# A change to a kernel

A Trainium2 kernel in Tile. Each change is traced through the code before it is run; then its result is given, and at the end why.

## The inputs

From the reference program:

~~~python
D_MODEL = 1024
BATCH = 1
SEQ = 128
DEPTH = 2
DEC_BATCH = 1
DEC_SEQ = 512
PAST_LEN = 128
GRID_W = 64
N_HEADS = 8
N_KV_HEADS = 2
HEAD_DIM = 64
GQ = N_HEADS // N_KV_HEADS
ATTN_W = N_HEADS * HEAD_DIM
KV_W = N_KV_HEADS * HEAD_DIM
WINDOW = 128
BLOCK = 128
ROPE_BASE = 10000.0
ROPE_PAIRS = HEAD_DIM // 4
LRU_W = 512
LRU_BLOCKS = 8
LRU_BW = LRU_W // LRU_BLOCKS
LRU_C = 8.0
CONV_W = 4
CONV_LEFT = 2
S5_W = 512
S5_GROUP_CH = 16
S5_GROUPS = S5_W // S5_GROUP_CH
S5_N = 64
D_FF = 2816
N_MOD = 9
RMS_EPS = 1e-6
NEG_INF = -1e30
IN_SPLITS = (ATTN_W, ATTN_W + KV_W, ATTN_W + 2 * KV_W, ATTN_W + 2 * KV_W + LRU_W,
             ATTN_W + 2 * KV_W + 2 * LRU_W, ATTN_W + 2 * KV_W + 2 * LRU_W + S5_W)
IN_COLS = IN_SPLITS[-1] + 3 * D_MODEL
kernel_name = "hybrid_lru_s5_swa_diffusion_step"
F32 = jnp.float32
~~~

The reference program's inputs, by name, type and shape:

~~~text
x_prompt: float32 [1, 128, 1024]
x_sample: float32 [1, 512, 1024]
c: float32 [1, 1024]
cache_k: float32 [1, 2, 128, 2, 64]
cache_v: float32 [1, 2, 128, 2, 64]
state_lru: float32 [1, 2, 2, 512]
state_ssm: float32 [1, 2, 2, 2, 32, 64]
c_ctx: float32 [1024]
w_mod: float32 [2, 1024, 9216]
b_mod: float32 [2, 9216]
g_pre: float32 [2, 3, 1024]
g_post: float32 [2, 3, 1024]
w_ffn_gate: float32 [2, 2, 1024, 2816]
w_ffn_up: float32 [2, 2, 1024, 2816]
w_ffn_down: float32 [2, 2, 2816, 1024]
w_in: float32 [2, 1024, 5376]
w_conv: float32 [2, 4, 512]
b_conv: float32 [2, 512]
w_lru_a: float32 [2, 2, 8, 64, 64]
b_lru_a: float32 [2, 2, 512]
w_lru_x: float32 [2, 2, 8, 64, 64]
b_lru_x: float32 [2, 2, 512]
lru_lambda: float32 [2, 2, 512]
s5_lambda_re: float32 [2, 2, 32, 64]
s5_lambda_im: float32 [2, 2, 32, 64]
s5_log_step: float32 [2, 2, 32]
s5_b_re: float32 [2, 2, 32, 64, 16]
s5_b_im: float32 [2, 2, 32, 64, 16]
s5_c_re: float32 [2, 2, 32, 16, 64]
s5_c_im: float32 [2, 2, 32, 16, 64]
s5_d: float32 [2, 512]
w_glu: float32 [2, 512, 2048]
attn_sink: float32 [2, 8]
w_o_lru: float32 [2, 512, 1024]
w_o_attn: float32 [2, 512, 1024]
w_out: float32 [2, 1024, 1024]
~~~

## The kernel

This version passes the check below. Parts that the changes do not touch are left out, as marked.

~~~python
import math
from contextlib import ExitStack
import numpy as np
import concourse.bass as bass
import concourse.tile as tile
from concourse import mybir
F32 = mybir.dt.float32
F32R = mybir.dt.float32r
BF16 = mybir.dt.bfloat16
AF = mybir.ActivationFunctionType
ALU = mybir.AluOpType
AX = mybir.AxisListType
P = 128
D = 1024
KC = 8
L = 2
T = 640
NT = 5
FF = 2816
NJ = 22
PHASES = {(0, 0): (11, 11), (0, 1): (8, 6, 8), (1, 0): (6, 8, 8), (1, 1): (6, 8, 8)}
PAIRED = ((1, 0), (1, 1))
TH = 320
TA = 384
TB = 256
EPS = 1e-6
class Builder:
    def __init__(self, ctx, tc, A, O, dbg=None, stop=None):
        self.tc, self.nc, self.A, self.O = tc, tc.nc, A, O
        self.dbg, self.stop = dbg, stop
        pool = lambda name, bufs, space=None: ctx.enter_context(
            tc.tile_pool(name=name, bufs=bufs, space=space) if space else tc.tile_pool(name=name, bufs=bufs))
        self.cp = pool("cp", 1)
        self.pp = pool("pp", 22)
        self.wp = pool("wp", 7)
        self.big = pool("big", 1)
        self.xp = pool("xp", 2)
        self.rawp = pool("rawp", 2)
        self.hlp = pool("hlp", 6)
        self.tmp = pool("tmp", 3)
        self.bg = pool("bg", 2)
        self.sm = pool("sm", 4)
        self.psm = pool("psm", 8, bass.MemoryType.PSUM)
        self.dr = pool("dr", 1, bass.MemoryType.DRAM)
        self.uid = 0
    def nm(self, s):
        self.uid += 1
        return f"{s}_{self.uid}"
    def P_(self, dt=F32, shape=None):
        return self.pp.tile(shape or [P, T], dt, tag="P", name=self.nm("P"))
    def W_(self):
        return self.wp.tile([P, 2560], F32, tag="W", name=self.nm("W"))
    def S_(self, n=1, dt=F32):
        return self.sm.tile([P, n], dt, tag=f"s{n}", name=self.nm("s"))
    def mm(self):
        return self.psm.tile([P, 512], F32, tag="mm", name=self.nm("mm"))
    def tr(self):
        return self.mm()
    def slab(self, src, after=()):
        nc = self.nc
        raw = self.rawp.tile([P, 1024], F32, tag="raw", name=self.nm("raw"))
        self.last_slab = nc.sync.dma_start(raw, src)
        out = []
        with ExitStack() as st:
            for x in after:
                st.enter_context(self.tc.issue_after(x.ins))
            for i in range(2):
                out.append(self.parts(raw[:, i * 512:(i + 1) * 512]))
        return out
    def parts(self, src):
        if self.spare:
            hi, lo = self.spare.pop(0)
        else:
            hi = self.hlp.tile([P, 512], F32R, tag="whi", name=self.nm("whi"))
            lo = self.hlp.tile([P, 512], F32R, tag="wlo", name=self.nm("wlo"))
        self.split(hi, lo, src)
        return hi, lo
    def mm3(self, ps, whi, wlo, ahi, alo, first, last):
        nc = self.nc
        nc.tensor.matmul(ps, whi, ahi, start=first, stop=False)
        nc.tensor.matmul(ps, whi, alo, start=False, stop=False)
        nc.tensor.matmul(ps, wlo, ahi, start=False, stop=last)
    def split(self, hi, lo, src, scale=None):
        nc = self.nc
        if scale is None:
            nc.scalar.copy(hi, src)
            return nc.vector.tensor_tensor(lo, src, hi.bitcast(F32), ALU.subtract)
        else:
            nc.scalar.mul(hi, src, scale)
            nc.vector.scalar_tensor_tensor(out=lo, in0=src, scalar=scale, in1=hi.bitcast(F32),
                                           op0=ALU.mult, op1=ALU.subtract)
    def silu_rows(self):
        nc = self.nc
        w = self.cp.tile([P, 2, 1024], F32, name="srows")
        for ci, name in enumerate(("c_ctx", "c")):
            for h in range(2):
# ... lines 97 to 99 left out
                t = self.tmp.tile([P, 512], F32, tag="tmp", name=self.nm("tmp"))
# ... lines 101 to 104 left out
    def mod_init(self):
        nc = self.nc
        self.mod = {}
        for l in range(L):
            b = self.cp.tile([P, 72], F32, name=f"bmod{l}")
            nc.sync.dma_start(b, self.A["b_mod"][l])
            gp = self.cp.tile([P, 24], F32, name=f"gpre{l}")
            nc.sync.dma_start(gp, self.A["g_pre"][l])
            gq = self.cp.tile([P, 24], F32, name=f"gpost{l}")
            nc.sync.dma_start(gq, self.A["g_post"][l])
            m = self.cp.tile([P, 2, 72], F32, name=f"mod{l}")
            self.mod[l] = dict(b=b, gpre=gp, gpost=gq, mm=m, m=[m[:, c] for c in range(2)])
    def first_norm(self):
        nc, A, v = self.nc, self.A, self.nc.vector
# ... lines 119 to 121 left out
        xs = [self.xp.tile([P, 1024], F32, tag="x", name=self.nm("x")) for _ in range(2)] + \
            [self.bg.tile([P, 1024], F32, tag="bg", name=self.nm("x")) for _ in range(2)] + \
            [wa[:, 1024:2048]]
        hT = self.new_hT()
        mods, slabs = [], []
        def load_x(t):
            nc.sync.dma_start(xs[t], A["x_all"][t])
        def load_mod():
            i = len(mods)
            if i % 4 < 2:
                w = self.W_()[:, :2048]
            elif i % 4 == 2:
                self.wbig = self.big.tile([P, 5120], F32, tag="big", name=self.nm("wmod"))
                w = self.wbig[:, :2048]
            else:
                w = self.wbig[:, 2048:4096]
            nc.sync.dma_start(w, A["w_mod0"][i])
            mods.append(w.rearrange("p (k c) -> p k c", k=KC))
        def load_slab():
            i = len(slabs)
            slabs.append(self.slab(A["w_up" if i == 1 else "w_gate"][0, 0, i // 2]))
# ... lines 143 to 145 left out
        sc = self.sm.tile([P, 2, 8, 2], F32, tag="sc", name="sc", bufs=1)
# ... lines 147 to 151 left out
        scb = self.tmp.tile([P, 8, 2, 16], F32, tag="tmp", name="scb")
        v.tensor_copy(scb, sc[:, 1].unsqueeze(3).to_broadcast([P, 8, 2, 16]))
        def take(t):
            x = xs[t]
            ss = self.S_()
            nc.scalar.activation(junk, x, AF.Square, scale=1.0 / 32.0, accum_out=ss)
            v.tensor_scalar(x, x, self.rstd(ss), None, ALU.mult)
            for q in range(2):
                ps = self.tr()
                for i in range(4):
                    nc.tensor.transpose(ps[:, i * P:(i + 1) * P], x[:, (4 * q + i) * P:(4 * q + i + 1) * P], self.ident)
                for i in range(4):
                    (nc.scalar.copy if i % 2 else v.tensor_copy)(xT[4 * q + i][:, t * P:(t + 1) * P], ps[:, i * P:(i + 1) * P])
        def block(kb):
# ... lines 166 to 171 left out
            r = self.tmp.tile([P, 512], F32, tag="tmp", name=self.nm("r"))
# ... lines 173 to 189 left out
            else:
                v.tensor_tensor(lo, xT[kb], hi.bitcast(F32), ALU.subtract)
        def product(kb):
            for (y, (c0, n)), ps in acc.items():
                whi, wlo = slabs[y][kb // 4]
                cs = slice(kb % 4 * P, kb % 4 * P + P)
                self.mm3(ps[:, :n], whi[:, cs], wlo[:, cs], hT[kb][0][:, c0:c0 + n], hT[kb][1][:, c0:c0 + n],
                         kb == 0, kb == KC - 1)
# ... lines 198 to 208 left out
    FP = (2, 4, 6)
    ORDER = "x3 s x4 c w s w s w w w w w w".split()
    def mod_tile(self, l, col, rows):
        nc = self.nc
        w = self.bg.tile([P, 1024], F32, tag="bg", name=self.nm("wmod"))
        nc.sync.dma_start(w, self.A["w_mod"][l, col])
        m = self.mod[l]["mm"][:, :, col]
        for c in range(2):
            jk = self.tmp.tile([P, 1024], BF16, tag="tmp", name=self.nm("junk"))
            nc.vector.scalar_tensor_tensor(out=jk, in0=w, scalar=1.0, in1=rows[:, c], op0=ALU.mult, op1=ALU.mult,
                                           accum_out=m[:, c:c + 1])
        nc.vector.tensor_tensor(m, m, self.mod[l]["b"][:, col:col + 1].to_broadcast([P, 2]), ALU.add)
    def rows(self, pg, f, pn):
        nc, v = self.nc, self.nc.vector
        s = self.tmp.tile([P, 512], F32, tag="tmp", name=self.nm("rows"))[:, :16]
# ... lines 224 to 228 left out
        if pn:
            l, ph = pn
            a = self.sm.tile([P, 2, 8], F32, tag="acol", name=self.nm("acol"), bufs=2)
# ... lines 232 to 236 left out
        ps = self.tr()
        nc.tensor.transpose(ps[:16, :P], s, self.ident)
        g = self.tmp.tile([32, P], F32, tag="tmp", name=self.nm("grow"))
        nc.scalar.copy(g[:16], ps[:16, :P])
        d = self.dr.tile([2, 1024], F32, tag=self.nm("gd"), name=self.nm("gd"))
# ... lines 242 to 249 left out
    def rstd(self, ss, ss2=None):
        nc = self.nc
        ms = self.S_()
        if ss2 is None:
            nc.vector.tensor_scalar(ms, ss, EPS, None, ALU.add)
        else:
            nc.vector.tensor_scalar(ms, ss, ss2, EPS, ALU.add, ALU.add)
        rs = self.S_()
        self.last_n = nc.gpsimd.tensor_tensor(rs, ms, self.mhalf, ALU.pow)
        return rs
    def prenorm(self, t, x, R, hT):
        nc, v = self.nc, self.nc.vector
        n = self.bg.tile([P, 1024], F32, tag="bg", name=self.nm("n"))
# ... lines 263 to 265 left out
        self.norm = (v.tensor_scalar(n, x, rs, None, ALU.mult), sq)
        def turn():
            self.turn(t, n, R, hT)
# ... lines 269 to 297 left out
    PIECES = {0: [(0, 128, 0, 0)], 1: [(0, 128, 0, 128)], 2: [(0, 64, 0, 256), (64, 64, 1, 0)],
              3: [(0, 128, 1, 64)], 4: [(0, 128, 1, 192)]}
    def combine(self, hT, hs, half, cs):
        nc, v, g = self.nc, self.nc.vector, self.nc.gpsimd
        T = {k: (z[:, 0, :, cs], z[:, 1, :, cs]) for k, z in hT.t.items()}
# ... lines 303 to 307 left out
        tl = lambda: self.tmp.tile([P, 512], F32, tag="tmp", name=self.nm("tc"))[:, :4 * n].rearrange("p (k t) -> p k t", k=4)
        f = lambda x: x.bitcast(F32)
        t1, u = tl(), tl()
        v.tensor_tensor(t1, f(T["B11"][0]), h12, ALU.subtract)
        v.tensor_tensor(t1, t1, f(T["B11"][1]), ALU.add)
# ... lines 313 to 315 left out
        g.tensor_tensor(t1, u, f(T["B21"][0]), ALU.subtract)
        g.tensor_tensor(t1, t1, f(T["B21"][1]), ALU.subtract)
# ... lines 318 to 320 left out
        return self.split(*T["T4"], t1)
    def flush(self):
        late, self.late = self.late, []
        for f in late:
            f()
    def new_hT(self, paired=False):
        class H(list):
            pass
        if paired:
            h = H()
            h.t = {k: self.wp.tile([P, 2, 4, TH], F32R, tag="W", name=self.nm("h" + k))
                   for k in ("B11", "B21", "T1", "T3", "T2", "B22", "T4")}
        else:
            q = [[self.wp.tile([P, 4, T], F32R, tag="W", name=self.nm("h")) for _ in range(2)] for _ in range(2)]
            h = H((q[0][k // 4][:, k % 4], q[1][k // 4][:, k % 4]) for k in range(KC))
            h.raw = q
        h.paired = paired
        return h
    def load_x(self, t, src):
        x = self.xp.tile([P, 1024], F32, tag="x", name=self.nm("x"))
        with self.tc.issue_after(self.last_slab.ins):
            self.nc.sync.dma_start(x, src)
        return x
    def post_half(self, t, nh, ps, part, R, add):
        nc, v = self.nc, self.nc.vector
        p = part[t][nh]
        g = R["G"][0 if t == 0 else 1][nh]
        ss = self.sm.tile([P, 1], F32, tag="ss", name=self.nm("ss"), bufs=12)
        if add:
            v.tensor_tensor(p, p, ps, ALU.add)
        f = p if add else ps
        nc.scalar.activation(ps if add else p, f, AF.Square, scale=1.0 / 32.0, accum_out=ss)
        v.tensor_tensor(p, f, g, ALU.mult)
        return ss
# ... lines 355 to 372 left out
    def ffn(self, l, i, hT, ph, nxt, last, first=None):
        nc, A = self.nc, self.A
        phases = PHASES[l, i]
        part = None
        dram = len(phases) > 2
        hidden = self.paired(l, i, hT) if hT.paired else self.plain(l, i, hT, first)
        it = iter(self.down_halves(l, i))
        for ch, n in enumerate(phases):
            hid = [next(hidden) for _ in range(n)]
            final = ch == len(phases) - 1
            if not dram and not final:
                part = self.new_part()
            if final:
                next(hidden, None)
                hTn = None if last else self.new_hT(nxt[1] != 1 and (nxt[0], nxt[1] // 2) in PAIRED)
                sst = [[None, None] for _ in range(NT)]
            for nh in range(2):
                ps = [self.mm() for _ in range(NT)]
                STG = self.stage(self.STG[0], hTn) if (final and nh == 1) else 0
                for jj in range(n - STG):
                    if last and final and nh == 0 and jj == 1:
                        w = self.W_()
                        self.xpre = [self.xp.tile([P, 1024], F32, tag="x", name=self.nm("x")) for _ in range(2)] + \
                            [self.bg.tile([P, 1024], F32, tag="bg", name=self.nm("x")) for _ in range(2)] + [w[:, :1024]]
                        for t in range(NT):
                            nc.sync.dma_start(self.xpre[t], self.xsrc[t])
                    if dram and final and nh == 0 and jj == 0:
                        part = self.new_part()
                        for t in range(NT):
                            nc.gpsimd.dma_start(part[t].whole, self.pd[t])
                    if final and nh == 0 and jj == 3:
                        R = self.rows((l, ph), 0.5, None if last else nxt)
                    whi, wlo = next(it)
                    for t in range(NT):
                        ts = slice(t * P, (t + 1) * P)
                        self.mm3(ps[t], hid[jj][0][:, ts], hid[jj][1][:, ts], whi, wlo, jj == 0, jj == n - 1)
                rest = self.rest(it, STG, hTn if final else None)
                for t in range(NT):
                    ts = slice(t * P, (t + 1) * P)
                    for r, (whi, wlo) in enumerate(rest):
                        jj = n - STG + r
                        self.mm3(ps[t], hid[jj][0][:, ts], hid[jj][1][:, ts], whi, wlo, jj == 0, jj == n - 1)
                    if final:
                        sst[t][nh] = self.post_half(t, nh, ps[t], part, R, True)
                        if nh == 1:
                            self.post(t, part[t], sst[t], R, hTn, last)
                    elif dram:
                        self.put(t, nh, ps[t], ch)
                    else:
                        nc.scalar.copy(part[t][nh], ps[t])
        return None if last else hTn
    def put(self, t, nh, ps, ch):
        nc = self.nc
        k = (5 * nh + t) % 4
        o = (self.xp if k % 2 else self.bg).tile([P, 512], F32, tag="x" if k % 2 else "bg", name=self.nm("put"))
        nc.scalar.copy(o, ps)
        d = self.pd[t][:, nh * 512:nh * 512 + 512]
        if ch:
            nc.gpsimd.dma_start(d, o, accum_op=ALU.add)
        else:
            nc.gpsimd.dma_start(d, o)
    def plain(self, l, i, hT, first):
        nc, A = self.nc, self.A
        ahead = None
        for j in range(NJ):
# ... lines 438 to 444 left out
            for h in self.HALF:
                c0, n = h
                if j == 0 and first:
                    pg, pu = first[1].pop((0, h)), first[1].pop((1, h))
                    if c0 == 0:
                        ahead = w, first[1].pop((2, h))
                else:
                    if ahead and j:
                        pg, ahead = ahead[1], None
                    else:
                        pg = self.gemm_fm(wg, range(KC), hT, n, c0)
                    pu = self.gemm_fm(wu, range(KC), hT, n, c0)
                    if j == 0 and c0 == 0:
                        self.flush()
                        w = self.slab(A["w_gate"][l, i, 1], self.norm)
                        ahead = w, self.gemm_fm(w, range(KC), hT, n, c0)
                t = self.tmp.tile([P, 512], F32, tag="tmp", name=self.nm("tmp"))[:, :n]
                nc.scalar.activation(t, pg[:, :n], AF.Tanh, scale=0.5)
                nc.vector.scalar_tensor_tensor(out=t, in0=t, scalar=1.0, in1=pg[:, :n], op0=ALU.add, op1=ALU.mult)
                nc.vector.scalar_tensor_tensor(out=t, in0=t, scalar=0.5, in1=pu[:, :n], op0=ALU.mult, op1=ALU.mult)
                self.prod = self.split(hh[:, c0:c0 + n], hl[:, c0:c0 + n], t)
            self.background(2 * j + 1)
            yield hh, hl
    def paired(self, l, i, hT):
        nc, A, v = self.nc, self.A, self.nc.vector
        big = self.big.tile([P, 5120], F32, tag="big", name=self.nm("raw2"))
        sets = [[big[:, o:o + 1024], big[:, o + 1024:o + 2048], big[:, o + 2048:o + 2560]] for o in (0, 2560)]
        N = NJ // 2
        todo = [(jp, m) for jp in range(N) for m in range(2)]
        k = [0]
        def opened(jp, m, extra=False):
            if extra:
                st = [self.rawp.tile([P, 1024], F32, tag="raw", name=self.nm("raw")) for _ in range(2)] + \
                    [self.P_(shape=[P, 512])]
            else:
                st = sets[k[0] % 2]
                k[0] += 1
            g = self.seven(A["w_pair"][l - 1, i, m, jp], st, hT.t, [self.P_(), self.P_()])
            return g, next(g)
        ahead = {}
        for jp in range(N):
            hid = [(self.P_(F32R), self.P_(F32R)) for _ in range(2)]
            for m in range(2):
                self.background(4 * jp + 2 * m)
                if jp == 0 and m == 0:
                    for x in range(2):
                        ahead[0, x] = opened(0, x)
                    self.flush()
                    with ExitStack() as es:
                        for x in self.norm:
                            es.enter_context(self.tc.issue_after(x.ins))
                        ahead[1, 0] = opened(1, 0, True)
                g, out = ahead.pop((jp, m), None) or opened(jp, m)
                for done in g:
                    for f, h in done:
                        z = out[f][:, h * TH:(h + 1) * TH]
                        if m == 0:
                            t = self.tmp.tile([P, 512], F32, tag="tmp", name=self.nm("tmp"))[:, :TH]
                            nc.scalar.activation(t, z, AF.Tanh, scale=-0.5 if f else 0.5)
                            v.scalar_tensor_tensor(out=z, in0=t, scalar=1.0, in1=z, op0=ALU.add, op1=ALU.mult)
                        else:
                            y = gate[f][:, h * TH:(h + 1) * TH]
                            v.scalar_tensor_tensor(out=z, in0=z, scalar=0.5, in1=y, op0=ALU.mult, op1=ALU.mult)
                            self.prod = self.split(*(x[:, h * TH:(h + 1) * TH] for x in hid[f]), z)
                if m == 0:
                    gate = out
                self.background(4 * jp + 2 * m + 1)
            del g, out
            yield hid[0]
            yield hid[1]
    def seven(self, src, st, T, out):
        nc, v, g = self.nc, self.nc.vector, self.nc.gpsimd
        x, y, s = st
        nc.sync.dma_start(x, src[:, :1024])
        self.last_slab = nc.sync.dma_start(y, src[:, 1024:])
        a11, a12, a21, a22 = x[:, :512], x[:, 512:], y[:, :512], y[:, 512:]
        add = lambda o, a, b: g.tensor_tensor(o, a, b, ALU.add)
        o = [[z[:, h * TH:(h + 1) * TH] for h in range(2)] for z in out]
        def product(ps, a, b, more=False):
            whi, wlo = self.parts(a)
            for k in range(4):
                cs = slice(k * P, (k + 1) * P)
                for e, (w, z) in enumerate(((whi, 0), (whi, 1), (wlo, 0))):
                    nc.tensor.matmul(ps[:, :TH], w[:, cs], T[b][:, z, k], start=not more and k == e == 0,
                                     stop=k == 3 and e == 2, skip_group_check=more)
        add(s, a21, a22)
        add(a21, a21, a11)
        pa, pb = self.mm(), self.mm()
        product(pa, a11, "B11")
        nc.scalar.copy(o[0][0], pa[:, :TH])
        add(a11, s, a11)
        product(pb, a12, "B21")
        v.tensor_tensor(o[0][0], o[0][0], pb[:, :TH], ALU.add)
        add(a12, a11, a12)
        yield out
        yield [(0, 0)]
        pe, pf = self.mm(), self.mm()
        product(pe, s, "T1")
        nc.scalar.copy(o[1][1], pe[:, :TH])
        product(pf, a21, "T3")
        v.tensor_tensor(o[1][1], o[1][1], pf[:, :TH], ALU.add)
        product(pa, a11, "T2", True)
        nc.scalar.copy(o[0][1], pa[:, :TH])
        nc.scalar.copy(o[1][0], pa[:, :TH])
        v.tensor_tensor(o[1][1], o[1][1], pa[:, :TH], ALU.add)
        yield [(1, 1)]
        product(pe, a12, "B22", True)
        v.tensor_tensor(o[0][1], o[0][1], pe[:, :TH], ALU.add)
        yield [(0, 1)]
        product(pf, a22, "T4", True)
        v.tensor_tensor(o[1][0], o[1][0], pf[:, :TH], ALU.add)
        yield [(1, 0)]
    def stage(self, n, hT):
        return n - 1 if hT is not None and hT.paired else n
    def rest(self, it, n, hT=None):
        if n:
            if hT is not None and hT.paired:
                self.spare = [tuple(self.P_(F32R, [P, 512]) for _ in range(2)) for _ in range(n - 6)]
            else:
                w = self.wp.tile([P, 5, 512], F32R, tag="W", name=self.nm("wr"))
                self.spare = [(w[:, 2 * i], w[:, 2 * i + 1]) for i in range(n - 6)]
        return [next(it) for _ in range(n)]
    def down_halves(self, l, i):
        for s in range(NJ):
            for h in self.slab(self.A["w_down"][l, i, s]):
                yield h
    def new_part(self):
        class H(list):
            pass
        b = self.big.tile([P, 5120], F32, tag="big", name=self.nm("part"))
        out = []
        for t in range(NT):
            p = H(b[:, (2 * t + h) * 512:(2 * t + h + 1) * 512] for h in range(2))
            p.whole = b[:, 1024 * t:1024 * t + 1024]
            out.append(p)
        return out
    def background(self, slot):
        for f in self.bgq.pop(slot, ()):
            f()
    def held(self, f):
        with self.tc.issue_after(self.prod.ins), self.tc.issue_after(self.last_slab.ins):
            f()
    def plan(self, s5, mods, first):
        q = {}
        for k, f in s5:
            q.setdefault(k, []).append(f)
        n = len(mods)
        free = [j for j in range(first, NJ)]
        for i, f in enumerate(mods):
            j = free[i * len(free) // n]
            f = lambda f=f: self.held(f)
            q.setdefault(2 * j + 1, []).append(f)
        if not hasattr(self, "srows"):
            q.setdefault(2 * first + 1, []).insert(0, lambda: self.held(self.silu_rows))
        self.bgq = q
    def cmul(self, ore, oim, ar, ai, br, bi, t1, t2, neg_im=False, eng=None):
        v = eng or self.nc.vector
        v.tensor_tensor(t1, ar, br, ALU.mult)
        v.tensor_tensor(t2, ai, bi, ALU.mult)
        v.tensor_tensor(ore, t1, t2, ALU.subtract)
        v.tensor_tensor(t1, ar, bi, ALU.mult)
        v.tensor_tensor(t2, ai, br, ALU.mult)
        if neg_im:
            v.scalar_tensor_tensor(out=oim, in0=t1, scalar=-1.0, in1=t2, op0=ALU.mult, op1=ALU.subtract)
        else:
            v.tensor_tensor(oim, t1, t2, ALU.add)
    def s5_prep(self, l):
        nc, A = self.nc, self.A
        v = nc.vector
        st = {}
        rec = self.cp.tile([P, 3, 32], F32, name=f"rec{l}")
        self.rec[l] = rec
        B = {}
        def alloc():
            big = self.big.tile([P, 5120], F32, tag="big", name=self.nm("s5p"))
# ... lines 620 to 708 left out
        def b2():
# ... lines 710 to 716 left out
            dd = self.tmp.tile([P, 8], F32, tag="tmp", name=self.nm("dd"))
            nc.sync.dma_start(dd, A["s5_d"][l])
            for q in range(4):
# ... lines 720 to 723 left out
                nc.gpsimd.dma_start(self.kd[l].rearrange("g c (j d) -> c g j d", d=16)[:, 8 * q:8 * q + 8, 7], k0[r])
        def asm():
            kt = self.ktd[l].rearrange("i (g d c) x -> d (i g) c x", g=4, d=2)
            nc.sync.dma_start(self.kd[l][:, :, 128:240], kt[0][:, :, 0:112])
            nc.sync.dma_start(self.kd[l][:, :, 0:112], kt[1][:, :, 16:128])
# ... lines 729 to 742 left out
        def finish(i):
# ... lines 744 to 755 left out
            for h in range(2):
                ps = self.tr()
                for k in range(4):
                    g, ri = 2 * h + k // 2, k % 2
                    nc.tensor.transpose(ps[:, k * P:(k + 1) * P], m1[:, g, ri], self.ident)
                nc.scalar.copy(mf[:, h * 512:(h + 1) * 512], ps)
            nc.gpsimd.dma_start(self.m1d[l][i], mf)
        def toep():
            for r in range(8):
                nc.sync.dma_start(self.m3d[l][r * 16:(r + 1) * 16],
                                  self.kd[l][:, :, r * 16:r * 16 + P].rearrange("g c x -> c g x"))
        bd = [lambda i=i: build(i) for i in range(8)]
        fn = [lambda i=i: finish(i) for i in range(8)]
        def a_():
            with self.tc.issue_after(self.turned.ins) if self.turned else ExitStack():
                a()
        s = self.SLOTS[l]
        return [(s[0], a_), (s[1], b1), (s[2], bd[0])] + \
            [x for i in range(7) for x in ((s[3 + i], fn[i]), (s[3 + i] + 1, bd[i + 1]))] + \
            [(s[10], fn[7]), (21, b2), (23, asm), (25, toep)]
    SLOTS = ((1, 3, 4, 7, 9, 11, 13, 15, 17, 19, 21), (1, 3, 5, 6, 8, 10, 12, 14, 16, 18, 20))
    def gemm_fm(self, w, kcs, act, n, c0):
        ps = self.mm()
        for x, kc in enumerate(kcs):
            whi, wlo = w[x // 4]
            cs = slice((x % 4) * P, (x % 4 + 1) * P)
            self.mm3(ps[:, :n], whi[:, cs], wlo[:, cs], act[kc][0][:, c0:c0 + n], act[kc][1][:, c0:c0 + n],
                     x == 0, x == len(kcs) - 1)
        return ps
    HALF = ((0, TA), (TA, TB))
    STG = (8, 7)
    def mixer(self, l, hT):
        nc, A, v = self.nc, self.A, self.nc.vector
        H = []
# ... lines 790 to 793 left out
        for _ in side:
            pass
        del qk, side
        scan = self.s5_scan(l, *H)
        lo_out = []
# ... lines 799 to 803 left out
        for _ in scan:
# ... lines 805 to 809 left out
        for _ in s5:
# ... lines 811 to 817 left out
        for nh in range(2):
            ps = [self.mm() for _ in range(NT)]
            STG = self.STG[1] if nh else 0
            for kc in range(KC - STG):
                if nh == 0 and kc == 2:
                    R = self.rows((l, 1), 1.0, (l, 2))
# ... lines 824 to 837 left out
    def s5_front(self, l, hT, H):
        nc = self.nc
        ws = [self.slab(self.A["w_in_fm"][l, 0])]
        for m in range(4):
            ut = self.bg.tile([P, 8, 80], F32, tag="bg", name=self.nm("ut"))
# ... lines 843 to 852 left out
        U = self.load_u()
        h, states = self.s5_states(l, U)
        H.extend(h)
        for _ in range(self.US):
            yield
        yield from states
    def load_u(self):
        U = self.W_().rearrange("p (g k) -> p g k", k=80)
        uv = self.ud.rearrange("(g c) (r k) -> r c g k", c=16, r=8)
        for r in range(8):
            self.nc.sync.dma_start(U[r * 16:(r + 1) * 16], uv[r])
        return U
    def dump(self, name, hl):
        if self.dbg_on(name):
            for i, (h, lo) in enumerate(hl):
                t = self.P_()
                self.nc.vector.tensor_tensor(t, h.bitcast(F32), lo.bitcast(F32), ALU.add)
                self.nc.gpsimd.dma_start(self.O["dbg_" + name][i * P:(i + 1) * P, :], t)
    def merge(self, l, hT, br, wname, act, acc, side=()):
        nc, A, v = self.nc, self.A, self.nc.vector
        stt = lambda o, a, s, b, o0, o1: v.scalar_tensor_tensor(out=o, in0=a, scalar=s, in1=b, op0=o0, op1=o1)
        glu = br == 1
        out = []
        wo = None
        for j in range(8):
            for x in side:
                next(x, None)
            wg = self.slab(A["w_in_fm"][l, 12 + 8 * br + j])
            if glu or j % 2 == 0:
                wo = self.slab(A[wname][l, j if glu else j // 2])
            if glu:
                hl = (self.P_(F32R), self.P_(F32R))
                out.append(hl)
            for c0, n in self.HALF:
                cs = slice(c0, c0 + n)
                pg = self.gemm_fm(wg, range(KC), hT, n, c0)
                tg = self.tmp.tile([P, 512], F32, tag="tmp", name=self.nm("tmp"))[:, :n]
                nc.scalar.activation(tg, pg[:, :n], AF.Tanh, scale=0.5)
                if not glu:
                    po = self.gemm_fm(wo[j % 2:j % 2 + 1], range(4), act, n, c0)
                    if br == 2:
                        stt(acc[j][:, cs], tg, 1.0, po[:, :n], ALU.add, ALU.mult)
                    else:
                        stt(tg, tg, 1.0, po[:, :n], ALU.add, ALU.mult)
                        v.tensor_tensor(acc[j][:, cs], acc[j][:, cs], tg, ALU.add)
                else:
                    pz = self.gemm_fm(wo[:1], range(4), act, n, c0)
                    pb = self.gemm_fm(wo[1:], range(4), act, n, c0)
                    tz = self.tmp.tile([P, 512], F32, tag="tmp", name=self.nm("tmp"))[:, :n]
                    nc.scalar.activation(tz, pb[:, :n], AF.Tanh, scale=0.5)
                    stt(tz, tz, 1.0, pz[:, :n], ALU.add, ALU.mult)
                    stt(tz, tg, 1.0, tz, ALU.add, ALU.mult)
                    stt(tz, tz, 0.5, acc[j][:, cs], ALU.mult, ALU.add)
                    self.split(hl[0][:, cs], hl[1][:, cs], tz, 0.5)
        return out
    def gelu2(self, x, n):
        nc, v = self.nc, self.nc.vector
        t = self.tmp.tile([P, 512], F32, tag="tmp", name=self.nm("tmp"))[:, :n]
        nc.scalar.activation(t, x, AF.Square, scale=math.sqrt(0.044715))
        v.scalar_tensor_tensor(out=t, in0=t, scalar=1.0, in1=x, op0=ALU.add, op1=ALU.mult)
        nc.scalar.activation(t, t, AF.Tanh, scale=math.sqrt(2.0 / math.pi))
        v.scalar_tensor_tensor(out=t, in0=t, scalar=1.0, in1=x, op0=ALU.add, op1=ALU.mult)
        return t
    def lru(self, l, hT, out):
        nc, A, v = self.nc, self.A, self.nc.vector
        lp = self.sm.tile([P, 52], F32, tag="lp", name=self.nm("lp"), bufs=1)
        nc.gpsimd.dma_start(lp, A["lru_prm"][l])
        lv = lp[:, 20:52].rearrange("p (d k m) -> p d k m", d=2, k=4)
        s = self.sm.tile([P, 8, 8], F32, tag="lrus", name=self.nm("lrus"), bufs=1)
# ... lines 922 to 937 left out
        hb = self.sm.tile([P, 2, 2, 4], F32, tag="hb", name=self.nm("hb"), bufs=1)
# ... lines 939 to 942 left out
        def conv(m):
# ... lines 944 to 949 left out
            xc = self.bg.tile([P, 1024], F32, tag="bg", name=self.nm("xc"))[:, :T]
# ... lines 951 to 963 left out
            xs = [self.xp.tile([P, 1024], F32R, tag="x", name=self.nm("xs"))[:, :T], self.P_(F32R)]
            self.split(*xs, xc)
            wls[m] = (whi, wlo), xs, xc
        def scan(m):
# ... lines 968 to 997 left out
            sts[m] = y
        def gate(m):
            y = sts.pop(m)
            w = self.slab(A["w_in_fm"][l, 8 + m])
            hl = (self.P_(F32R), self.P_(F32R))
            out.append(hl)
            for c0, n in self.HALF:
                ps = self.gemm_fm(w, range(KC), hT, n, c0)
                t = self.gelu2(ps[:, :n], n)
                v.scalar_tensor_tensor(out=t, in0=t, scalar=0.5, in1=y[:, c0:c0 + n], op0=ALU.mult, op1=ALU.mult)
                self.split(hl[0][:, c0:c0 + n], hl[1][:, c0:c0 + n], t)
# ... lines 1009 to 1016 left out
    def s5_states(self, l, U):
        nc, A, v = self.nc, self.A, self.nc.vector
        H = self.big.tile([P, 5120], F32, tag="big", name=self.nm("H")).rearrange("p (r g k) -> p r g k", r=2, g=32)
        fin = self.sm.tile([P, 2, 32], F32, tag="fin", name=self.nm("fin"), bufs=1)
        ini = self.sm.tile([P, 2, 32], F32, tag="ini", name=self.nm("ini"), bufs=1)
        nc.gpsimd.dma_start(ini, A["s5_init"][l])
        def gen():
            for i in range(8):
                m1 = self.bg.tile([P, 4, 2, P], F32, tag="bg", name=self.nm("m1"))
# ... lines 1026 to 1042 left out
    def s5_scan(self, l, H, fin):
        v = self.nc.gpsimd
        rec = self.rec[l]
        t = self.sm.tile([P, 2, 2, 2, 32], F32, tag="s5t", name=self.nm("s5t"), bufs=1)
# ... lines 1047 to 1065 left out
    def s5_out(self, l, H, out):
        nc, A, v = self.nc, self.A, self.nc.vector
        H, fin = H
        U = self.load_u()
        yv = self.yd.rearrange("(g c) (s k) -> s c g k", c=16, s=8)
        def load(i):
            m2 = self.bg.tile([P, 4, 2, P], F32, tag="bg", name=self.nm("m2"))
            nc.sync.dma_start(m2.rearrange("p g r m -> p (g r m)"), self.m2d[l][i])
            m3 = self.P_(shape=[P, 4, P])
            nc.sync.dma_start(m3, self.m3d[l][:, 4 * i:4 * i + 4])
            return m2, m3
# ... lines 1077 to 1100 left out
        ps = self.tr()
        nc.tensor.transpose(ps[:64, :P], fin.rearrange("p r g -> p (r g)"), self.ident)
        ft = self.tmp.tile([64, P], F32, tag="tmp", name=self.nm("ft"))
# ... lines 1104 to 1121 left out
    def qkv(self, l, hT, side):
        nc, A, v = self.nc, self.A, self.nc.vector
# ... lines 1124 to 1129 left out
        kh, kl = (self.wp.tile([P, 2, 1280], F32R, tag="W", name=self.nm("kT")) for _ in range(2))
        V = self.P_().rearrange("p (t x) -> p t x", t=NT)
# ... lines 1132 to 1136 left out
        def rope(dst, ps, t, nh):
# ... lines 1138 to 1144 left out
            tp = self.tmp.tile([P, 512], F32, tag="tmp", name=self.nm("tmp"))[:, :nh * 64]
# ... lines 1146 to 1215 left out
    QS = (0, 1, 2)
    US = 9
    AS = 1
    def attention(self, l, qk, out, side):
        nc, A, v = self.nc, self.A, self.nc.vector
        q, kh, kl, V, cv = qk
        sink = self.sm.tile([P, 2, 8], F32, tag="sink", name=self.nm("sink"), bufs=1)
        nc.gpsimd.dma_start(sink[:, 0], A["attn_sink"][l:l + 1, :].to_broadcast([P, 8]))
        v.tensor_scalar(sink[:, 1], sink[:, 0], -1.0, None, ALU.mult)
        plan = {0: (768, 128, [0], {}),
                1: (0, 384, ["c", 1, 2], {2: 1}),
                2: (0, 512, ["c", 1, 2, 3], {1: 0, 3: 1}),
                3: (256, 512, [2, 3, 4, "c"], {0: 0, 2: 1}),
                4: (384, 384, [3, 4, "c"], {0: 0})}
        def scores(pr, t):
            m4 = self.sm.tile([P, 6, 2], F32, tag="m4", name=self.nm("m4"), bufs=4)
# ... lines 1232 to 1256 left out
        def turn(t, pts):
            n = plan[t][1]
            pT = []
            for g in range(2):
                ps = self.tr()
                for b in range(n // P):
                    nc.tensor.transpose(ps[:, b * P:(b + 1) * P], pts[g][:, b * P:(b + 1) * P], self.ident)
                pT.append(self.P_(shape=[P, 512]))
                nc.scalar.copy(pT[g][:, :n], ps[:, :n])
            return pT
        def values(pr, t, pT):
            c0, n, vb, mk = plan[t]
            po = self.mm()
            for b in range(n // P):
                for g in range(2):
                    vv = cv if vb[b] == "c" else V[:, vb[b]]
                    nc.tensor.matmul(po[64 * g:64 * g + 64, :P], vv[:, 64 * g:64 * g + 64],
                                     pT[g][:, b * P:(b + 1) * P], start=b == 0, stop=b == n // P - 1)
            if t == 0:
                out.append((self.P_(F32R), self.P_(F32R)))
            ts = slice(t * P, (t + 1) * P)
            self.split(out[pr][0][:, ts], out[pr][1][:, ts], po[:, :P])
        items = [(pr, t) for pr in range(4) for t in range(NT)]
        LAG = 3
# ... lines 1281 to 1292 left out
    def dbg_on(self, k):
        return "dbg_" + k in self.O
    def lru_out(self):
        ps = self.tr()
        self.nc.tensor.transpose(ps[:16, :P], self.lfin.rearrange("p l d m -> p (l d m)"), self.ident)
        lf = self.tmp.tile([16, P], F32, tag="tmp", name="lf")
        self.nc.scalar.copy(lf, ps[:16, :P])
        self.nc.gpsimd.dma_start(self.O["new_lru"].rearrange("l d (m p) -> (l d m) p", p=P), lf)
    def run(self):
        nc = self.nc
        self.bgq, self.late, self.last_n, self.turned, self.spare = {}, [], None, None, []
        self.ident = self.cp.tile([P, P], F32, name="ident")
        self.mhalf = self.cp.tile([P, 1], F32, name="mhalf")
        nc.vector.memset(self.mhalf, -0.5)
        self.econ = self.cp.tile([P, 1], F32, name="econ")
        nc.vector.memset(self.econ, math.e)
        self.hpi = self.cp.tile([P, 1], F32, name="hpi")
        nc.vector.memset(self.hpi, math.pi / 2)
        self.lfin = self.cp.tile([P, L, 2, 4], F32, name="lfin")
        self.rec = {}
        dr = lambda n, s: self.dr.tile(s, F32, tag=n, name=n)
# ... lines 1314 to 1322 left out
        with self.tc.manual_schedule(engines={nc.sync.engine}):
            hT, first = self.first_norm()
            idb = self.cp.tile([P, P], BF16, name="identb")
            nc.vector.tensor_copy(idb, self.ident)
            self.identb = idb
            mf = self.bg.tile([P, 2, P], F32, tag="bg", name="maskf")
            nc.sync.dma_start(mf, self.A["mask"])
            self.mask = self.cp.tile([P, 2, P], BF16, name="mask")
            nc.vector.tensor_copy(self.mask, mf)
        for l in range(L):
            modq = lambda ll, cols: [lambda c=c: self.mod_tile(ll, c, self.srows) for c in cols]
            self.plan(self.s5_prep(0) if l == 0 else [], modq(l, range(16, 64)), 0 if l else 3)
            hT = self.ffn(l, 0, hT, 0, (l, 1), self.stop == "ffn0", first if l == 0 else None)
# ... lines 1336 to 1340 left out
            if l + 1 < L:
                self.plan(self.s5_prep(l + 1), modq(l, range(64, 72)) + modq(l + 1, range(16)), 9)
            else:
                self.plan([(7, self.lru_out)], modq(l, range(64, 72)), 0)
            hT = self.ffn(l, 1, hT, 2, (l + 1, 0), l == L - 1)
HEADS = [0, 4, 1, 5, 2, 6, 3, 7]
def _layout(inp):
# ... lines 1348 to 1354 left out
    a["w_mod0"] = c(g["w_mod"][0, :, :2048].reshape(KC, P, 2, KC, P)
                    .transpose(3, 1, 0, 2, 4).reshape(KC, P, 2048))
    a["ccT"] = c(np.stack([g["c_ctx"].reshape(KC, P).T, g["c"].reshape(KC, P).T], 2))
    a["b_mod"] = c(g["b_mod"].reshape(L, 72, P).transpose(0, 2, 1))
    a["g_pre"] = c(g["g_pre"].reshape(L, 24, P).transpose(0, 2, 1))
    a["g_post"] = c(g["g_post"].reshape(L, 24, P).transpose(0, 2, 1))
    for k, n in (("w_gate", "w_ffn_gate"), ("w_up", "w_ffn_up")):
        a[k] = c(g[n].reshape(L, 2, KC, P, NJ, P).transpose(0, 1, 4, 3, 2, 5).reshape(L, 2, NJ, P, 1024))
        a[k] = a[k][:L - 1]
    w = np.stack([g["w_ffn_gate"], g["w_ffn_up"]], 2)[1:]
    a["w_pair"] = c(w.reshape(L - 1, 2, 2, 2, 4, P, NJ // 2, 2, P).transpose(0, 1, 2, 6, 5, 7, 3, 4, 8)
                    .reshape(L - 1, 2, 2, NJ // 2, P, 2048))
    w = g["w_ffn_down"].reshape(L, 2, NJ, P, 2, 512)
    a["w_down"] = np.empty((L, 2, NJ, P, 1024), np.float32)
    for (l, i), phases in PHASES.items():
        order = [(j, nh) for x, n in enumerate(phases) for nh in range(2)
                 for j in range(sum(phases[:x]), sum(phases[:x]) + n)]
        halves = np.stack([w[l, i, j, :, nh] for j, nh in order])
        a["w_down"][l, i] = halves.reshape(NJ, 2, P, 512).transpose(0, 2, 1, 3).reshape(NJ, P, 1024)
    w_in = g["w_in"]
    cols = np.concatenate([w_in[:, :, 1792:2304], w_in[:, :, 768:1792], w_in[:, :, 2304:]], 2)
# ... lines 1376 to 1379 left out
    a["w_glu"] = c(g["w_glu"].reshape(L, 4, P, 2, 8, P).transpose(0, 4, 2, 3, 1, 5).reshape(L, 8, P, 1024))
    o_sl = lambda w: c(w.reshape(L, 4, P, 4, 2, P).transpose(0, 3, 2, 4, 1, 5).reshape(L, 4, P, 1024))
    a["w_ol"] = o_sl(g["w_o_lru"])
    a["w_oa"] = o_sl(g["w_o_attn"].reshape(L, 8, 64, D)[:, HEADS].reshape(L, 512, D))
    a["w_out"] = c(g["w_out"].reshape(L, 4, 2, P, 2, 512).transpose(0, 4, 1, 3, 2, 5).reshape(L, 8, P, 1024))
    fm = lambda x: x.reshape(L, -1, 4, P).transpose(0, 3, 1, 2)
    dirs = np.stack([g["b_lru_a"], g["b_lru_x"], g["lru_lambda"], g["state_lru"][0]], 2)
    a["lru_prm"] = c(np.concatenate([fm(g["w_conv"]).reshape(L, P, 16), fm(g["b_conv"]).reshape(L, P, 4),
# ... lines 1388 to 1418 left out
OUTS = {"y_prompt": (128, 1024), "y_sample": (512, 1024), "new_k": (L, 128, 128), "new_v": (L, 128, 128),
        "new_lru": (L, 2, 512), "new_ssm": (L, 2, 2, 32, 64)}
def kernel(**inputs):
# ... lines 1422 to 1425 left out
    A = {k: nc.dram_tensor(k, v.shape, mybir.dt.from_np(v.dtype), kind="ExternalInput").ap() for k, v in arrays.items()}
    O = {k: nc.dram_tensor(k, s, F32, kind="ExternalOutput").ap() for k, s in OUTS.items()}
# ... lines 1428 to 1435 left out
~~~

## The check

Each version is built for the chip and then run in the instruction-level simulator with its race detector on. The run must end, and the outputs must be finite and agree with the reference within bounds. A version can fail by a data race, a semaphore race, a deadlock, NaN or inf, wrong values, a read of memory that it has not written, or a refusal by the build. The simulator fills memory that was never written with NaN and refuses most reads of bytes that still belong to an earlier tile. Tile gives a tile its slot at its first write; tiles of one tag take their slots in the order in which the code first writes them, while other ready work may be reordered; a deadlock over slots is found when the kernel is built.

## Change 1, to the kernel above

~~~diff
--- before.py
+++ after.py
@@ -18,8 +18,8 @@
 NT = 5
 FF = 2816
 NJ = 22
-PHASES = {(0, 0): (11, 11), (0, 1): (8, 6, 8), (1, 0): (6, 8, 8), (1, 1): (6, 8, 8)}
-PAIRED = ((1, 0), (1, 1))
+PHASES = {(l, i): (11, 11) for l in range(2) for i in range(2)}
+PAIRED = ()
 TH = 320
 TA = 384
 TB = 256
@@ -465,95 +465,6 @@
                 self.prod = self.split(hh[:, c0:c0 + n], hl[:, c0:c0 + n], t)
             self.background(2 * j + 1)
             yield hh, hl
-    def paired(self, l, i, hT):
-        nc, A, v = self.nc, self.A, self.nc.vector
-        big = self.big.tile([P, 5120], F32, tag="big", name=self.nm("raw2"))
-        sets = [[big[:, o:o + 1024], big[:, o + 1024:o + 2048], big[:, o + 2048:o + 2560]] for o in (0, 2560)]
-        N = NJ // 2
-        todo = [(jp, m) for jp in range(N) for m in range(2)]
-        k = [0]
-        def opened(jp, m, extra=False):
-            if extra:
-                st = [self.rawp.tile([P, 1024], F32, tag="raw", name=self.nm("raw")) for _ in range(2)] + \
-                    [self.P_(shape=[P, 512])]
-            else:
-                st = sets[k[0] % 2]
-                k[0] += 1
-            g = self.seven(A["w_pair"][l - 1, i, m, jp], st, hT.t, [self.P_(), self.P_()])
-            return g, next(g)
-        ahead = {}
-        for jp in range(N):
-            hid = [(self.P_(F32R), self.P_(F32R)) for _ in range(2)]
-            for m in range(2):
-                self.background(4 * jp + 2 * m)
-                if jp == 0 and m == 0:
-                    for x in range(2):
-                        ahead[0, x] = opened(0, x)
-                    self.flush()
-                    with ExitStack() as es:
-                        for x in self.norm:
-                            es.enter_context(self.tc.issue_after(x.ins))
-                        ahead[1, 0] = opened(1, 0, True)
-                g, out = ahead.pop((jp, m), None) or opened(jp, m)
-                for done in g:
-                    for f, h in done:
-                        z = out[f][:, h * TH:(h + 1) * TH]
-                        if m == 0:
-                            t = self.tmp.tile([P, 512], F32, tag="tmp", name=self.nm("tmp"))[:, :TH]
-                            nc.scalar.activation(t, z, AF.Tanh, scale=-0.5 if f else 0.5)
-                            v.scalar_tensor_tensor(out=z, in0=t, scalar=1.0, in1=z, op0=ALU.add, op1=ALU.mult)
-                        else:
-                            y = gate[f][:, h * TH:(h + 1) * TH]
-                            v.scalar_tensor_tensor(out=z, in0=z, scalar=0.5, in1=y, op0=ALU.mult, op1=ALU.mult)
-                            self.prod = self.split(*(x[:, h * TH:(h + 1) * TH] for x in hid[f]), z)
-                if m == 0:
-                    gate = out
-                self.background(4 * jp + 2 * m + 1)
-            del g, out
-            yield hid[0]
-            yield hid[1]
-    def seven(self, src, st, T, out):
-        nc, v, g = self.nc, self.nc.vector, self.nc.gpsimd
-        x, y, s = st
-        nc.sync.dma_start(x, src[:, :1024])
-        self.last_slab = nc.sync.dma_start(y, src[:, 1024:])
-        a11, a12, a21, a22 = x[:, :512], x[:, 512:], y[:, :512], y[:, 512:]
-        add = lambda o, a, b: g.tensor_tensor(o, a, b, ALU.add)
-        o = [[z[:, h * TH:(h + 1) * TH] for h in range(2)] for z in out]
-        def product(ps, a, b, more=False):
-            whi, wlo = self.parts(a)
-            for k in range(4):
-                cs = slice(k * P, (k + 1) * P)
-                for e, (w, z) in enumerate(((whi, 0), (whi, 1), (wlo, 0))):
-                    nc.tensor.matmul(ps[:, :TH], w[:, cs], T[b][:, z, k], start=not more and k == e == 0,
-                                     stop=k == 3 and e == 2, skip_group_check=more)
-        add(s, a21, a22)
-        add(a21, a21, a11)
-        pa, pb = self.mm(), self.mm()
-        product(pa, a11, "B11")
-        nc.scalar.copy(o[0][0], pa[:, :TH])
-        add(a11, s, a11)
-        product(pb, a12, "B21")
-        v.tensor_tensor(o[0][0], o[0][0], pb[:, :TH], ALU.add)
-        add(a12, a11, a12)
-        yield out
-        yield [(0, 0)]
-        pe, pf = self.mm(), self.mm()
-        product(pe, s, "T1")
-        nc.scalar.copy(o[1][1], pe[:, :TH])
-        product(pf, a21, "T3")
-        v.tensor_tensor(o[1][1], o[1][1], pf[:, :TH], ALU.add)
-        product(pa, a11, "T2", True)
-        nc.scalar.copy(o[0][1], pa[:, :TH])
-        nc.scalar.copy(o[1][0], pa[:, :TH])
-        v.tensor_tensor(o[1][1], o[1][1], pa[:, :TH], ALU.add)
-        yield [(1, 1)]
-        product(pe, a12, "B22", True)
-        v.tensor_tensor(o[0][1], o[0][1], pe[:, :TH], ALU.add)
-        yield [(0, 1)]
-        product(pf, a22, "T4", True)
-        v.tensor_tensor(o[1][0], o[1][0], pf[:, :TH], ALU.add)
-        yield [(1, 0)]
     def stage(self, n, hT):
         return n - 1 if hT is not None and hT.paired else n
     def rest(self, it, n, hT=None):
@@ -772,8 +683,8 @@
         s = self.SLOTS[l]
         return [(s[0], a_), (s[1], b1), (s[2], bd[0])] + \
             [x for i in range(7) for x in ((s[3 + i], fn[i]), (s[3 + i] + 1, bd[i + 1]))] + \
-            [(s[10], fn[7]), (21, b2), (23, asm), (25, toep)]
-    SLOTS = ((1, 3, 4, 7, 9, 11, 13, 15, 17, 19, 21), (1, 3, 5, 6, 8, 10, 12, 14, 16, 18, 20))
+            [(s[10], fn[7]), (s[11], b2), (s[11] + 2, asm), (s[11] + 4, toep)]
+    SLOTS = ((1, 3, 4, 8, 12, 16, 20, 24, 28, 32, 36, 36), (1, 3, 5, 8, 12, 16, 20, 24, 28, 32, 36, 36))
     def gemm_fm(self, w, kcs, act, n, c0):
         ps = self.mm()
         for x, kc in enumerate(kcs):
@@ -883,6 +794,8 @@
             if glu:
                 hl = (self.P_(F32R), self.P_(F32R))
                 out.append(hl)
+            for f in self.mixq.pop((br, j), ()):
+                f()
             for c0, n in self.HALF:
                 cs = slice(c0, c0 + n)
                 pg = self.gemm_fm(wg, range(KC), hT, n, c0)
@@ -1331,7 +1244,10 @@
             nc.vector.tensor_copy(self.mask, mf)
         for l in range(L):
             modq = lambda ll, cols: [lambda c=c: self.mod_tile(ll, c, self.srows) for c in cols]
-            self.plan(self.s5_prep(0) if l == 0 else [], modq(l, range(16, 64)), 0 if l else 3)
+            self.plan(self.s5_prep(0) if l == 0 else [], modq(l, range(16, 40)), 0 if l else 3)
+            self.mixq = {}
+            for x, f in enumerate(modq(l, range(40, 64))):
+                self.mixq.setdefault((0, x // 2) if x < 16 else (1, x - 16), []).append(f)
             hT = self.ffn(l, 0, hT, 0, (l, 1), self.stop == "ffn0", first if l == 0 else None)
             if self.stop == "ffn0":
                 return
@@ -1360,10 +1276,6 @@
     a["g_post"] = c(g["g_post"].reshape(L, 24, P).transpose(0, 2, 1))
     for k, n in (("w_gate", "w_ffn_gate"), ("w_up", "w_ffn_up")):
         a[k] = c(g[n].reshape(L, 2, KC, P, NJ, P).transpose(0, 1, 4, 3, 2, 5).reshape(L, 2, NJ, P, 1024))
-        a[k] = a[k][:L - 1]
-    w = np.stack([g["w_ffn_gate"], g["w_ffn_up"]], 2)[1:]
-    a["w_pair"] = c(w.reshape(L - 1, 2, 2, 2, 4, P, NJ // 2, 2, P).transpose(0, 1, 2, 6, 5, 7, 3, 4, 8)
-                    .reshape(L - 1, 2, 2, NJ // 2, P, 2048))
     w = g["w_ffn_down"].reshape(L, 2, NJ, P, 2, 512)
     a["w_down"] = np.empty((L, 2, NJ, P, 1024), np.float32)
     for (l, i), phases in PHASES.items():
~~~

### Trace

1. The hunks, in the diff's order.
 - Constants: `PHASES` becomes `(11, 11)` for all four (l, i), and `PAIRED` becomes `()`. These reach `ffn`, `new_hT`, `stage`, `rest` and the packing of `w_down`.
 - `paired` and `seven` are deleted. With them go the `big` tile `raw2`, their `raw` tiles, extra `P` tiles, and their PSUM tiles of tag `mm`.
 - `s5_prep` and `SLOTS`: a twelfth entry `s[11]`. The finishes move to slots 8, 12, 16, 20, 24, 28, 32, 36, and `b2`, `asm`, `toep` to 36, 38, 40. This concerns the `big` tile `s5p` and the tags that the pieces use.
 - `merge`: pops `self.mixq` at (br, j). Touches tags `bg` and `tmp`, and columns of `mm`.
 - `run`: `modq(l, range(16, 64))` is cut to `range(16, 40)`, and columns 40 to 63 go to `mixq`.
 - `_layout`: `w_gate` and `w_up` keep both layers, and `w_pair` goes.

2. Is any reader of the deleted code left? `ffn` picks `self.paired(l, i, hT) if hT.paired else self.plain(...)`. In `ffn`, `new_hT` receives `(...) in PAIRED`, which is False for an empty tuple, so `h.paired` is False for what `ffn` makes. The call inside `mixer` is left out. `first_norm` calls `self.new_hT()`, which is False. `plain` for l = 1 reads `A["w_gate"][l, i, 1]`, and the deleted slice `[:L - 1]` restores that layer. `w_pair` was read only in `paired`. Closed on the printed lines.

3. Do the packed down weights agree with the new phases? `_layout` iterates `PHASES.items()`: for x = 0, j = 0..10 for nh 0, then for nh 1; for x = 1, j = 11..21 likewise. `ffn` consumes `next(it)` for ch 0 nh 0 (11), nh 1 (11), then ch 1 nh 0 (11), and nh 1 with STG = 8: 3 in the loop and 8 from `rest`. The total is 44 = 2·NJ. `rest` makes n − 6 = 2 spare pairs in a [P, 5, 512] tile, at indices 0 to 3. Closed.

4. `dram = len(phases) > 2` is now False in all four FFNs, so `put` and the read of `self.pd` are not reached there. In its place `if not dram and not final: part = self.new_part()` runs at ch = 0, and `nc.scalar.copy(part[t][nh], ps[t])` writes the sums. At ch = 1 `post_half(..., True)` adds into `part`, so no `part` bytes are read unwritten. `hid` takes 11 pairs, which is 22 `P` tiles against `pp` with 22 slots, the same count as (0, 0) before. This data path closes.

5. Are the mod columns ready when used? The order is 9 groups of 8 columns. Phase 0's rows with pn = (l, 1) need columns up to 39, if a phase owns 24 columns; `range(16, 40)` covers those beside the first 16. Columns 40 to 55 go to (0, 0)..(0, 7), two each, and 56 to 63 to (1, 0)..(1, 7). `merge` runs j = 0..7 for each br, and both keys are popped if `mixer` calls br 0 and br 1. The calls are left out, but the branch code names br 2 as the one that first writes `acc`, br 1 as the one that produces the result, and the other as br 0. The next use is `R = self.rows((l, 1), 1.0, (l, 2))`, within the output product. `srows` was queued at slot 2·3 + 1 = 7 in the first FFN. The new pieces are a DMA to a `bg` tile and Vector operations on SBUF, with legal operands. No fault is seen here.

6. Slot arithmetic. `plain` runs `self.background(2 * j + 1)` after each j; the even call lies in left-out lines, and slot 4 was already used in the kernel before. With NJ = 22 the slots run to 43, so 40 is reached. Slot 36 holds `fn[7]` before `b2` in list order, and `bd[7]` is at 33. Every piece is called, and in order.

7. Lifetime of the S5 scratch. `alloc` contains `big = self.big.tile([P, 5120], F32, tag="big", name=self.nm("s5p"))`, and `self.big = pool("big", 1)` has one slot. `new_part` takes `b = self.big.tile([P, 5120], F32, tag="big", ...)` from the same tag. In (0, 0), `hid = [next(hidden) for _ in range(n)]` with n = 11 runs j = 0..10, with slots up to 2·10 + 1 = 21. Then `new_part` is called and `part` is first written after those products. Before the change, `SLOTS[0]` ended with `fn[7]` at 21 and `b2` at 21; only `asm` at 23 and `toep` at 25 followed, and their printed lines are DRAM-to-DRAM copies. So the scratch was finished just before `part`. (The hidden generator pauses at its `yield`, after background slot 21.)

8. Can the new slots still finish before `part`? By slot 21 only `fn[0]`..`fn[3]` (8, 12, 16, 20) and `bd[0]`..`bd[4]` (the last at 21) are traced. `fn[4]` at 24, `bd[5]` at 25, up to `fn[7]` and `b2` at 36 come in the second phase, after `part` is written. In (0, 1) the same holds now: its phases were (8, 6, 8) with `part` made only in the final phase, and are now (11, 11), with `s5_prep(1)` ending at 36.

9. Do those late pieces touch `s5p`? The bodies of `alloc` and `build` and most of `finish` and `b2` are left out. The tile is 5120 columns, taken by `alloc` within the dictionary `B` of the preparation, and `build`, `finish` and `b2` are the closures over it. That some late piece reads it is very likely but not printed.

10. If one does, is the wait a cycle or mere delay? The first `nc.scalar.copy(part[0][0], ps[0])` needs the one `big` slot, which is released only after the last accessor of `s5p`. Other ready work may be reordered past it. Count PSUM: the nh = 0 products hold 5 of 8 `mm` slots, and their copies cannot run. The nh = 1 products want 5 more; 3 get slots, and the fourth waits. Tiles of tag `mm` get slots in code order, so the gate and up tiles of j = 11 and the `tr()` tiles in `finish(4)` (`ps = self.tr()`) stand behind it. `finish(4)` therefore cannot transpose, and later pieces behind it in the order of their tiles stay held. `s5p` is not released, `part` gets no slot, `ps` is not evacuated. That is a closed cycle, independent of timing.

11. Could removal of `raw2` or the wider pools relieve it? `raw2` was in the same one-slot tag but only in layer 1, and no second `big` slot was added. It does not.

12. Weighing. The data path, weight packing and mod columns hold on the printed lines. The one conflict is `s5p` against `part` in a tag with one slot, with the stretched slots on one side and `new_part` after slot 21 on the other. It is met at build, when slots are handed out. What remains open is whether the left-out late pieces read the `big` tile. The forecast is a deadlock over slots, found when the kernel is built.

Verdict before the run: it deadlocks (chance of passing: 10 in 100).

### Result

The version deadlocked.

~~~text
DeadlockException: Deadlock detected!
Tile sink_3406_21887 (needed by I-21888, InstDMACopy from kernel.py::1136) is waiting for a slot of tag 'sink' of pool 'sm' (bufs=1); all of that tag's slots are held by sink_892_5976.
Tile ini_3468_22234 (needed by I-22235, InstDMACopy from kernel.py::935) is waiting for a slot of tag 'ini' of pool 'sm' (bufs=1); all of that tag's slots are held by ini_954_6323.
Tile lp_3657_23124 (needed by I-23125, InstDMACopy from kernel.py::832) is waiting for a slot of tag 'lp' of pool 'sm' (bufs=1); all of that tag's slots are held by lp_1143_7213.
Tile part_331_2315 (needed by I-2546, InstTensorCopy from kernel.py::422) is waiting for a slot of tag 'big' of pool 'big' (bufs=1); all of that tag's slots are held by s5p_105_666.
Tile raw_392_2731 (needed by I-2732, InstDMACopy from kernel.py::62) is waiting for a slot of tag 'raw' of pool 'rawp' (bufs=2); all of that tag's slots are held by raw_382_2651, raw_387_2691.
Tile whi_385_2657 (needed by I-2659, InstTensorCopy from kernel.py::86) is waiting for a slot of tag 'whi' of pool 'hlp' (bufs=6); all of that tag's slots are held by whi_365_2527, whi_373_2573, whi_375_2577, whi_378_2613, whi_380_2617, whi_383_2653.
Tile mm_370_2554 (needed by I-2565, InstMatmult from kernel.py::80) is waiting for a slot of tag 'mm' of pool 'psm' (bufs=8); all of that tag's slots are held by mm_332_2316, mm_333_2317, mm_334_2318, mm_335_2319, mm_336_2320, mm_367_2551, mm_368_2552, mm_369_2553.
If the tiles on a line above must be live at the same time, raise bufs= for their tag or give some of them another tag.
  line 1340, in kernel: with tile.TileContext(nc, schedule_with_timeline_sim=True) as tc:
~~~

## Trying a fix

Steps 7 to 10 found this fault: `part_331_2315`, needed by I-2546, waits on tag `big` (bufs=1), held by `s5p_105_666`. `mm_370_2554` then waits behind eight held `mm` slots. Both rows of `SLOTS` must finish `b2` by 21, since (0, 1) now makes `part` there too.

~~~diff
--- before.py
+++ after.py
@@ -685,5 +685,5 @@
             [x for i in range(7) for x in ((s[3 + i], fn[i]), (s[3 + i] + 1, bd[i + 1]))] + \
             [(s[10], fn[7]), (s[11], b2), (s[11] + 2, asm), (s[11] + 4, toep)]
-    SLOTS = ((1, 3, 4, 8, 12, 16, 20, 24, 28, 32, 36, 36), (1, 3, 5, 8, 12, 16, 20, 24, 28, 32, 36, 36))
+    SLOTS = ((1, 3, 4, 7, 9, 11, 13, 15, 17, 19, 21, 21), (1, 3, 5, 6, 8, 10, 12, 14, 16, 18, 20, 21))
     def gemm_fm(self, w, kcs, act, n, c0):
         ps = self.mm()
~~~

Both preparations now end their scratch work by slot 21, before `new_part`; only `asm` at 23 and `toep` at 25 follow, whose printed copies use DRAM. Eleven hidden pairs fill all 22 `P` slots, as (0, 0) already did beside its preparation. The new risk is the `bg` tiles of `mixq` inside `merge`, beside left-out side work, and plain layer 1, which the deadlock hid. Their columns precede `rows((l, 1), 1.0, (l, 2))`, so a pass is likely. Chance of passing: 80 in 100.

The patched version passed the check.

The run confirms that the shorter `SLOTS` rows close the deadlock for the check; on a chip it was not run. That is a cure: two phases, unpaired code and `mixq` stay, and only the stretched overlap into the second phase is given up. "must finish `b2` by 21" guesses that the left-out lines of `b2` use `s5p`. The lines left out after the printed ones of `asm` may belong to it too. The new rows and the computed slots give every piece of both preparations the slot that it had before the change. The row for `(0, 1)` was not tested alone.

## Why change 1 failed

A tag's only slot passes on after the last accessor of the tile that holds it. Background pieces on that tile must therefore come before the next tile's first write, or be able to run while that write waits. Here `hid` with n = 11 runs background slots up to 21, and then `part` is written. The later pieces cannot run while it waits: the `tr()` tiles of `finish(4)` stand behind `mm_370_2554`, and the sums that wait to be copied into `part` are among the tiles that hold the eight `mm` slots.

The rule comes from the code and the message. Before the change, `fn[7]` and `b2` of layer 0 ended at 21, and `(0, 1)` made `part` only in its last phase. Which left-out body holds `s5p` is not shown.

On a chip. The build stops while the instructions are being ordered, so no program exists and nothing reaches a chip.

The trace in hindsight. The forecast was right, by the right cause. Steps 7, 8 and 10 decided it, and the message bears them out.

Step 11 is false in "the wider pools": no pool is widened in the change.

Recounted and right: 44 halves, four finishes by slot 21, `bd[7]` at 33.

Step 9 rested on left-out bodies; the message settles that `s5p` is still held, though not by which piece. Step 8's same clash in `(0, 1)` is likely but not shown, since the build stopped in the first FFN, and the patched version shortened both rows at once. In the failing version, "`s5_prep(1)` ending at 36" is true only up to `fn[7]` and `b2`: `asm` and `toep` follow at 38 and 40, as step 1 counts.

The patched version passed with the weight packing, the plain layer 1 and the moved mod columns as the change wrote them, so no second fault was hidden there.

To carry over. When background pieces are moved to later slots, compare the last slot that uses a scratch tile with the slot at which the next tile of the same one-slot tag is first written, and count whether waiting sums then exhaust the PSUM slots those pieces need.
